# A change to a kernel

A Trainium2 kernel in raw Bass. Each change is traced through the code before it is run; then its result is given, and at the end why.

## The inputs

From the reference program:

~~~python
D_MODEL = 1024
BATCH = 1
SEQ = 256
DEPTH = 1
N_MEM = 256
D_MIX = D_MODEL
D_MLSTM = D_MIX // 2
N_MLSTM_HEADS = 4
MLSTM_HEAD_DIM = D_MLSTM // N_MLSTM_HEADS
MLSTM_CHUNK = 128
CONV_WIDTH = 5
D_GMLP = D_MIX - D_MLSTM
N_GMLP_GROUPS = 4
GMLP_GROUP_DIM = D_GMLP // N_GMLP_GROUPS
GMLP_CHUNK = 128
N_GATES = 4 * N_MLSTM_HEADS
PROJ_COLS = 4 * D_MLSTM + N_GATES + 2 * D_GMLP
N_XATTN_HEADS = 4
XATTN_HEAD_DIM = D_MODEL // N_XATTN_HEADS
N_EXPERT_GROUPS = 4
EXPERTS_PER_GROUP = 8
N_EXPERTS = N_EXPERT_GROUPS * EXPERTS_PER_GROUP
TOP_K_IN_GROUP = 2
D_EXPERT = D_MODEL // 2
MOE_BLOCK = 128
RMS_EPS = 1e-6
LN_EPS = 1e-5
NEG_INIT = -1e30
DEPTH_2 = 2
N_BRANCHES = 3
NORM_EPS = 1e-6
D_HYENA = 512
HYENA_EMB_DIM = 33
HYENA_FILTER_ORDER = 64
HYENA_FAST_DECAY_PCT = 0.3
HYENA_SLOW_DECAY_PCT = 1.5
HYENA_DECAY_TARGET = 1e-2
GLA_HEADS = 4
GLA_KEY_DIM = 512
GLA_VALUE_DIM = 512
GLA_HEAD_K = GLA_KEY_DIM // GLA_HEADS
GLA_HEAD_V = GLA_VALUE_DIM // GLA_HEADS
GLA_CHUNK = 64
def setup_inputs(seed=0):
    out = dict(first_inputs(seed))
    for name, value in second_inputs(seed + 1).items():
        if name != "x":
            out[name + "_2"] = value
    return out
def setup_inputs(seed=0):
    import zlib
    import numpy as np
    out = dict(_drawn_inputs(seed))
    spreads = {}
    factors = {'conv_b': 4.993, 'b_rg': 8.0, 'ln_v_b': 5.698}
    for name, (base, spread) in spreads.items():
        noise = np.random.default_rng([zlib.crc32(name.encode()), seed]).standard_normal(out[name].shape)
        drawn = base * np.exp(spread * noise) if base else spread * noise
        out[name] = jnp.asarray(drawn.astype(out[name].dtype))
    for name, factor in factors.items():
        out[name] = (out[name] * factor).astype(out[name].dtype)
    return out
~~~

## The kernel

This version passes the check below. Parts that the changes do not touch are left out, as marked.

~~~python
import concourse.bass as bass
from concourse import mybir
import contextlib
import numpy as np
F32 = mybir.dt.float32
F32R = mybir.dt.float32r
BF16 = mybir.dt.bfloat16
I32 = mybir.dt.int32
ALU = mybir.AluOpType
ACT = mybir.ActivationFunctionType
AX = mybir.AxisListType
T = 256
# ... lines 13 to 17 left out
GROUPS = 16
UNITS_PER_GROUP = 12
U_B2 = U_MOE + GROUPS * UNITS_PER_GROUP
# ... lines 21 to 40 left out
CON = {}
_n = 0
for _name, _w in [("ident", 128), ("ones", 128), ("le", 128), ("ge", 128), ("lt", 128),
                  ("mf", 128), ("mb", 128), ("onehot", 512), ("iota", 64), ("cf", 130), ("cb", 130),
                  ("m1", 128), ("m2", 64), ("edge", 64), ("lrone", 1)]:
    CON[_name] = _n
    _n += _w
N_CON = _n
def constants():
# ... lines 50 to 52 left out
    def put(name, a):
        c[:a.shape[0], CON[name]:CON[name] + a.shape[1]] = a
    put("ident", (s == t).astype(np.float32))
    put("ones", np.ones((128, 128), np.float32))
    put("le", (s <= t).astype(np.float32))
# ... lines 58 to 65 left out
    put("iota", np.broadcast_to(np.arange(64, dtype=np.float32)[None], (128, 64)))
    le = (s <= t).astype(np.float32)
    cf = np.concatenate([le - le[:, 63:64], le[:, 63:64], 1.0 - le[:, 63:64]], axis=1)
# ... lines 69 to 73 left out
    for a in (0, 64):
        m1[a:a + 64, a:a + 64] = le[:64, :64]
# ... lines 76 to 107 left out
class Signal:
    def __init__(self, nc, name, step=1):
        self.sem, self.step, self.n, self.at, self.known = nc.alloc_semaphore(name), step, 0, {}, False
    def up(self, *event):
        self.n += self.step
        if event:
            assert self.at.setdefault(event, self.n) == self.n, (self.sem.name, event)
        return self.sem, self.step
# ... lines 116 to 119 left out
    def now(self):
        return self.sem, self.n
class Port:
    def __init__(self, engine=None):
        self.engine, self.met, self.chunk = engine, {}, 0
    def wait_ge(self, sem, value):
        if self.met.get(sem.name, 0) < value:
            self.met[sem.name] = value
            if self.engine:
                self.engine.wait_ge(sem, value)
    def then_inc(self, sem, step):
        return self
    def matmul(self, *a, **k):
        return self.engine.matmul(*a, **k) if self.engine else self
    def transpose(self, *a):
        return self.engine.transpose(*a) if self.engine else self
    def activation(self, *a, **k):
        return self.engine.activation(*a, **k) if self.engine else self
# ... lines 138 to 141 left out
    def tensor_scalar(self, *a):
        return self.engine.tensor_scalar(*a) if self.engine else self
    def scalar_tensor_tensor(self, *a):
        return self.engine.scalar_tensor_tensor(*a) if self.engine else self
    def tensor_copy(self, *a):
        return self.engine.tensor_copy(*a) if self.engine else self
# ... lines 148 to 173 left out
BASE = 16896
# ... lines 175 to 185 left out
CON_WIDTH = {"iota": 64, "onehot": 512, "cf": 130, "cb": 130, "m2": 64, "edge": 64, "lrone": 1}
# ... lines 187 to 196 left out
def homes():
# ... lines 198 to 206 left out
    assert u == U_B2 + R
# ... lines 208 to 210 left out
class Region:
    def __init__(self, nc, start, end):
        self.nc, self.o, self.end = nc, start, end
    def __call__(self, name, shape, dt=F32, keep=True):
# ... lines 215 to 220 left out
        assert self.o <= self.end, (name, self.o, self.end)
        return t
class Memory:
    def __init__(self, nc):
        def at(name, shape, off, dt=F32):
            return nc.alloc_sbuf_tensor_at(name, shape, dt, offset=off)
        fix = Region(nc, BASE, 229344)
        self.X = fix("X", [128, 2, 1024])
        HA_AT = fix.o
        self.HA = fix("HA", [128, 8, 256], F32R)
        LA_AT = fix.o
        self.LA = fix("LA", [128, 8, 256], F32R)
        HB_AT = fix.o
        self.HB = fix("HB", [128, 8, 256], F32R)
        LB_AT = fix.o
        self.LB = fix("LB", [128, 8, 256], F32R)
# ... lines 237 to 242 stand in the diff
        self.JNK = fix("JNK", [128, 2, 512], BF16)
        self.DIAG = fix("DIAG", [128, 2, 128])
        self.RING = fix("RING", [128, R, 2048], keep=False)
        self.RINGL = fix("RINGL", [128, R, 2048], F32R)
        Z, ZEND = fix.o, fix.end
        self.P = [nc.alloc_psum_tensor(f"P{i}", [128, 512], F32) for i in range(8)]
        z = Region(nc, Z, ZEND)
# ... lines 250 to 275 left out
        self.DN = z("DN", [128, 4])
        self.QX = at("QX", [128, 4, 256], Z + 16384)
        self.PX = at("PX", [128, 2, 2, 256], Z + 28672)
        self.PTX = at("PTX", [128, 2, 256], Z + 32768)
        K1_AT = ZEND - 8192
        WF_AT = Z + 34816
        WR_AT = WF_AT + 16384
        assert WR_AT + 8192 <= K1_AT - 8192
# ... lines 284 to 298 stand in the diff
        self.HF = z("HF", [128, 2, 2, 512])
        self.HBI = z("HBI", [1, 512])
        self.XTMP = z("XTMP", [128, 512])
        self.W3 = z("W3", [64, 1024])
        assert z.o == WR_AT
        self.ZP = z("ZP", [33, 256])
        self.W1 = z("W1", [33, 64])
# ... lines 306 to 330 left out
        assert WF_AT + 4096 + 16384 <= K1_AT - 8192
# ... lines 332 to 382 left out
        assert SM_AT + 8192 <= K1_AT
# ... lines 384 to 402 left out
        self.free = {b: [] for b in range(8)}
        self.bank = {}
        self.held = set()
        self.turn, self.misc = 0, 0
    def con(self, name, a=0, b=None, p=128):
        c = CON[name]
# ... lines 409 to 417 left out
    def next_bank(self, event, hold=False):
        while self.turn % 4 in self.held:
            self.turn += 1
        b = self.turn % 4
        self.turn += 1
        if hold:
            self.held.add(b)
        self.bank[event] = b
# ... lines 426 to 430 left out
    def begin(self):
        self.free = {b: [] for b in range(8)}
        self.held = set()
        self.turn, self.misc = 0, 0
def plain(ap):
    return ap.bitcast(F32)
# ... lines 437 to 441 left out
class Signals:
    def __init__(self, nc):
        self.every = []
        def signal(name, step=1):
# ... lines 446 to 450 left out
        self.turn = signal("turn")
        self.product = signal("product")
        self.gathered = signal("gathered")
        self.combined = signal("combined")
        self.gen_p = signal("gen_p")
        self.hi = signal("hi")
        self.square = signal("square")
# ... lines 458 to 460 left out
        self.evac = signal("evac")
# ... lines 462 to 468 left out
        self.scale = signal("scale")
        self.norm_lo = signal("norm_lo")
        self.act_lo = signal("act_lo")
        self.drain = signal("drain")
# ... lines 473 to 499 left out
def hi_half(e, m, s, c):
# ... lines 501 to 503 left out
    elif c >= B2:
# ... lines 505 to 510 left out
def lo_half(e, m, s, c):
    e.wait_ge(*s.hi[c])
    e.tensor_tensor(m.lo(c), m.raw(c), plain(m.hi(c)), ALU.subtract).then_inc(*s.lo_of(c).up(c))
# ... lines 514 to 517 left out
def square(e, m, s, x, column, scale, *event, width=512):
    n = s.square.n
    e.wait_ge(s.square.sem, n - 1)
    e.activation(m.JNK[:, n % 2 if n > 1 else 0, 0:width], x, ACT.Square, bias=0.0, scale=scale,
                 accum_out=column).then_inc(*s.square.up(*event))
def mean_square(e, m, s, tag, t, n):
    square(e, m, s, m.X[:, t, n * 512:(n + 1) * 512], m.SM[:, 200 + 2 * t + n:201 + 2 * t + n], (1.0 / D) ** 0.5, tag, t, n)
# ... lines 525 to 537 left out
    e.activation(y, y, ACT.Exp, scale=-0.5).then_inc(*s.root.up(tag, t))
# ... lines 539 to 544 left out
    e.scalar_tensor_tensor(a, y, mean, y, ALU.mult, ALU.mult).then_inc(*s.rstd.up("step", tag, t))
# ... lines 546 to 552 left out
def rstd_diagonal(e, m, s, tag, t, before=None):
# ... lines 554 to 569 left out
        m.free[b] = [(s.norm_lo, (tag, t, 4 * i + 3))]
# ... lines 571 to 576 left out
def norm_lo(e, m, s, tag, hi, lo, gain, t, i):
    ta = slice(t * 128, (t + 1) * 128)
    e.wait_ge(*s.norm_hi[tag, t, 4 * i + 3])
    for q in range(4):
        k = 4 * i + q
        e.scalar_tensor_tensor(lo[:, k, ta], m.P[4 + 2 * t + i][:, q * 128:(q + 1) * 128], m.par(gain, k),
                               plain(hi[:, k, ta]), ALU.mult, ALU.subtract).then_inc(*s.norm_lo.up(tag, t, k))
# ... lines 584 to 606 left out
    m.free[b] = [freed]
# ... lines 608 to 659 left out
        m.free[b] = [freed(1)]
def stream_tile(e, m, s, c0, j, t, a, freed, pairs=(0, 1, 2, 3)):
# ... lines 662 to 667 left out
    elif j == 3:
        p.then_inc(*s.stream.up("t0", c0 + j))
    if j == 3:
        m.free[b] = [freed]
# ... lines 672 to 711 left out
        e.tensor_tensor(v, v, m.LNG[:, :], ALU.mult).then_inc(*s.gained.up("mult", t))
# ... lines 713 to 715 left out
def tensor_mixer(e, m, s):
# ... lines 717 to 751 left out
    p.then_inc(*s.turn.up("columns"))
    m.free[7] = [(s.drain, ("columns",))]
# ... lines 754 to 783 left out
    y = Operand(m.HA, m.LA, lambda k, t: (s.act_hi, ("y", k)), lambda k, t: (s.act_lo, ("y", k)))
# ... lines 785 to 795 left out
def tensor_scores(e, m, s, h):
# ... lines 797 to 806 left out
    m.free[4] = [(s.drain, ("weights", h))]
# ... lines 808 to 814 left out
    m.free[5] = [(s.drain, ("exponents", h))]
def tensor_numerators(e, m, s, h):
# ... lines 817 to 825 left out
    m.free[b] = [(s.evac, ("caug", h))]
    e.wait_ge(*s.drain["weights", h])
# ... lines 828 to 833 left out
    m.free[6] = [(s.drain, ("outs", h))]
# ... lines 835 to 838 left out
    m.free[7] = [(s.drain, ("inters", h))]
# ... lines 840 to 845 left out
def tensor_heads(e, m, s, p_):
# ... lines 847 to 854 left out
    p.then_inc(*s.turn.up("heads", p_))
    m.free[b] = [(s.act_lo, ("y", 2 * p_ + 1))]
# ... lines 857 to 869 left out
    m.free[b] = [(s.drain, ("gmlp", 2 * half + 1))]
def scalar_mixer(e, m, s):
# ... lines 872 to 899 left out
    for t, landed in enumerate((s.mem0_in, s.mem1_in)):
        for n in range(2):
            e.wait_ge(*landed[0])
            square(e, m, s, m.MEM[:, t, n * 512:(n + 1) * 512], m.SM[:, 200 + 2 * t + n:201 + 2 * t + n],
# ... lines 904 to 928 left out
    e.activation(rt, rt, ACT.Exp, scale=-1.0).then_inc(*s.func.up("exp f"))
# ... lines 930 to 945 left out
    e.activation(rt, rt, ACT.Exp, scale=-1.0).then_inc(*s.func.up("row scales"))
# ... lines 947 to 1031 left out
    bank = m.P[m.bank[QK_CHUNK[i]]]
# ... lines 1033 to 1055 left out
    e.activation(y, y, ACT.Exp, scale=-0.5).then_inc(*s.func.up("root", *tag))
def scalar_weights(e, m, s, h):
    e.wait_ge(*s.drain["exponents", h])
    e.activation(m.MN[:, h % 2, :], m.MN[:, h % 2, :], ACT.Exp).then_inc(*s.func.up("weights", h))
# ... lines 1060 to 1075 left out
def scalar_head_square(e, m, s, h):
    e.wait_ge(*s.drain["out", h])
    for t in range(2):
        square(e, m, s, m.HS[:, t, h * 128:(h + 1) * 128], m.SM[:, 4 + h * 2 + t:5 + h * 2 + t], 1.0, "head", h, t, width=128)
def scalar_heads(e, m, s, p):
    e.wait_ge(*s.turn["heads", p])
# ... lines 1082 to 1090 left out
def vector_mixer(e, m, s):
# ... lines 1092 to 1096 left out
    e.wait_ge(*s.square["mix", 0, 0])
# ... lines 1098 to 1108 left out
    e.wait_ge(*s.square["mix", 1, 0])
# ... lines 1110 to 1120 left out
    for t in range(2):
        e.wait_ge(*s.square["mem", t, 1])
# ... lines 1123 to 1140 left out
    e.scalar_tensor_tensor(m.FG[:, :, :], m.FG[:, :, :], 0.0, m.RT1[:, :, :], ALU.min, ALU.subtract).then_inc(*s.vec.up("lf"))
# ... lines 1142 to 1152 left out
    e.tensor_tensor(m.IG[:, :, :], m.IG[:, :, :], m.RT1[:, :, :], ALU.subtract).then_inc(*s.vec.up("u"))
# ... lines 1154 to 1174 left out
    e.wait_ge(*s.turn["columns"])
# ... lines 1176 to 1191 left out
    for t in range(2):
        e.wait_ge(*s.vec["rstd", "ln"])
        e.tensor_scalar(m.GV[:, t, :], m.GV[:, t, :], m.SM[:, 24 + 2 * t:25 + 2 * t], m.SM[:, 2 + t:3 + t],
                        ALU.subtract, ALU.mult).then_inc(*s.vec.up("centred", t))
# ... lines 1196 to 1226 left out
def vector_square(e, m, s, t):
    e.tensor_tensor_reduce(m.JNK[:, 1, :], m.X[:, t, 512:1024], m.X[:, t, 512:1024], 1.0 / D, 0.0, ALU.mult, ALU.add,
                           m.SM[:, 201 + 2 * t:202 + 2 * t]).then_inc(*s.square_v.up(t))
def vector_norm_root(e, m, s, tag, t, before):
    e.wait_ge(*s.square[tag, t, 1])
# ... lines 1232 to 1234 left out
def vector_conv(e, m, s, i):
    out = m.QK[:, i, :]
    e.wait_ge(*s.evac["qk", i])
    for j in (0, 1, 3, 4):
        if j:
            e.wait_ge(*s.conv.now)
# ... lines 1241 to 1252 left out
def vector_weights(e, m, s, h):
# ... lines 1254 to 1270 left out
    e.wait_ge(*s.func["weights", h])
# ... lines 1272 to 1274 left out
    p.then_inc(*s.drain.up("weights", h))
# ... lines 1276 to 1294 left out
def vector_head_norm(e, m, s, p):
    ss = m.SM[:, 4 + 4 * p:8 + 4 * p]
    e.wait_ge(*s.square["head", 2 * p + 1, 1])
# ... lines 1298 to 1307 left out
def vector_heads(e, m, s, p):
    e.wait_ge(*s.act_hi["y", 2 * p + 1])
    for q in (2 * p, 2 * p + 1):
        e.scalar_tensor_tensor(m.LA[:, q, :], m.P[m.bank["heads", p]][:, (q % 2) * 256:(q % 2) * 256 + 256],
                               m.par("g_head", q), plain(m.HA[:, q, :]), ALU.mult, ALU.subtract).then_inc(*s.act_lo.up("y", q))
def vector_gated(e, m, s, half):
# ... lines 1314 to 1318 left out
    for g in (2 * half, 2 * half + 1):
        e.wait_ge(*s.act_hi["y", 4 + g])
        e.tensor_tensor(m.LA[:, 4 + g, :], m.GU[:, g, :], plain(m.HA[:, 4 + g, :]),
                        ALU.subtract).then_inc(*s.act_lo.up("y", 4 + g))
# ... lines 1323 to 1326 left out
def sync_attend(e, m, s, A):
# ... lines 1328 to 1347 left out
    e.wait_ge(*s.act_lo["att", 7])
# ... lines 1349 to 1360 left out
def tensor_attend(e, m, s):
# ... lines 1362 to 1371 left out
    m.free[b] = [(s.drain, ("bias",))]
# ... lines 1373 to 1383 left out
    att = Operand(m.HB, m.LB, lambda k, t: (s.act_hi, ("att", k)), lambda k, t: (s.act_lo, ("att", k)))
    step = lambda j: stream_rows(e, m, s, (57, 58, 59, 60), j, att, lambda t: (s.drain, ("attended", t, 0)))
# ... lines 1386 to 1409 left out
    m.free[b] = [(s.evac, ("att exp", h))]
def tensor_att_turn(e, m, s, h):
# ... lines 1412 to 1418 left out
    p.then_inc(*s.turn.up("att", h))
    m.free[6] = [(s.drain, ("att turned", h))]
def tensor_att_out(e, m, s, h):
# ... lines 1422 to 1430 left out
    m.free[7] = [(s.act_lo, ("att", 2 * h + 1))]
# ... lines 1432 to 1475 left out
def scalar_att_exp(e, m, s, h):
    sm = m.SM[:, 160 + 8 * (h % 2):168 + 8 * (h % 2)]
    e.wait_ge(*s.vec["att max", h])
    if h > 1:
        e.wait_ge(*s.turn["att", h - 2])
    for t in range(2):
        p = e.activation(m.PX[:, h % 2, t, :], m.P[4 + h % 2][:, t * 256:(t + 1) * 256], ACT.Exp, bias=sm[:, 2 + t:3 + t],
                         scale=XS, accum_out=sm[:, 4 + t:5 + t])
# ... lines 1484 to 1489 left out
def vector_attend(e, m, s):
# ... lines 1491 to 1510 left out
    e.tensor_tensor(m.WRL[:, :, :], m.WR[:, :, :], plain(m.WRH[:, :, :]), ALU.subtract).then_inc(*s.vec.up("wrl"))
# ... lines 1512 to 1521 left out
    e.wait_ge(*s.square["moe", 0, 1])
# ... lines 1523 to 1545 left out
def vector_att_turn(e, m, s, h):
    e.wait_ge(*s.turn["att", h])
# ... lines 1548 to 1550 left out
def vector_att_out(e, m, s, h):
    e.wait_ge(*s.act_hi["att", 2 * h + 1])
    for k in range(2):
        e.tensor_tensor(m.LB[:, 2 * h + k, :], m.P[7][:, k * 256:(k + 1) * 256], plain(m.HB[:, 2 * h + k, :]),
                        ALU.subtract).then_inc(*s.act_lo.up("att", 2 * h + k))
def tensor_route_lower(e, m, s):
    for t in range(2):
        e.wait_ge(*s.drain["attended", t, 0])
    for i in range(2):
# ... lines 1560 to 1567 left out
        p.then_inc(*s.turn.up("route", i))
        m.free[b] = [(s.act_lo, ("route", 2 * i + 1))]
def tensor_route_upper(e, m, s, t):
    e.wait_ge(*s.drain["attended", t, 1])
    for i in range(2):
# ... lines 1573 to 1578 left out
        p.then_inc(*s.turn.up("route", t, i))
        m.free[b] = [(s.act_lo, ("route", 5 + 2 * i, t))]
def tensor_route(e, m, s):
    b = m.next_bank("logits")
    assert b != 1
# ... lines 1584 to 1587 left out
    for k in range(8):
        if k < 4:
            hi, lo = m.RXH[:, k, :], m.RXL[:, k, :]
            e.wait_ge(*s.act_lo["route", k])
        else:
# ... lines 1593 to 1595 left out
            for t in range(2):
                e.wait_ge(*s.act_lo["route", k, t])
# ... lines 1598 to 1602 left out
    m.free[b] = [(s.evac, ("logits",))]
# ... lines 1604 to 1608 left out
    p.then_inc(*s.turn.up("logits"))
# ... lines 1610 to 1616 left out
    e.matmul(m.P[1][:, 192:224], m.ONB[:, :], m.MB[:, 1, :], start=False, stop=True).then_inc(*s.product.up("places"))
    m.free[1] = [(s.count, ("ready",))]
def scalar_route_lower(e, m, s):
    for i in range(2):
        e.wait_ge(*s.turn["route", i])
# ... lines 1622 to 1627 left out
def scalar_route_upper(e, m, s, t, q):
    k = 4 + q
    e.wait_ge(*s.turn["route", t, 1])
# ... lines 1631 to 1652 left out
def gpsimd_route(e, m, s):
# ... lines 1654 to 1659 left out
    e.tensor_tensor(m.NLO[:, 1, :], m.XN[:, :], plain(m.NHI[:, 1, :]), ALU.subtract).then_inc(*s.gained.up("moe"))
# ... lines 1661 to 1671 left out
def vector_route_lower(e, m, s):
    for i in range(2):
        for q in range(2):
            k = 2 * i + q
            e.wait_ge(*s.act_hi["route", 2 * i + 1])
            e.scalar_tensor_tensor(m.RXL[:, k, :], m.P[4 + i][:, q * 256:(q + 1) * 256], m.par("g_moe", k),
                                   plain(m.RXH[:, k, :]), ALU.mult, ALU.subtract).then_inc(*s.act_lo.up("route", k))
def vector_route_upper(e, m, s, t, q):
    k, ta = 4 + q, slice(t * 128, (t + 1) * 128)
    e.wait_ge(*s.act_hi["route", 5 + q // 2 * 2, t])
    e.scalar_tensor_tensor(m.RUL[:, q, ta], m.P[6 - 2 * t + q // 2][:, (q % 2) * 128:(q % 2) * 128 + 128],
                           m.par("g_moe", k), plain(m.RUH[:, q, ta]), ALU.mult, ALU.subtract).then_inc(*s.act_lo.up("route", k, t))
# ... lines 1684 to 1688 left out
def numbered(e, m, s, rest, tag):
    shape = list(rest.shape)
    io = m.con("iota", 0, shape[2]).unsqueeze(1).broadcast_to(shape)
# ... lines 1692 to 1696 left out
def one_hot(e, m, s, rest, index, hot, tag):
    shape = list(rest.shape)
    io = m.con("iota", 0, shape[2]).unsqueeze(1).broadcast_to(shape)
    e.wait_ge(*s.vec["first", tag])
    e.tensor_tensor(hot, io, spread(index, *shape), ALU.is_equal).then_inc(*s.vec.up("hot", tag))
def vector_route(e, m, s):
    e.wait_ge(*s.square["moe", 1, 1])
# ... lines 1704 to 1709 left out
    e.scalar_tensor_tensor(m.NLO[:, 0, :], m.X[:, 0, :], m.SM[:, 12:13], plain(m.NHI[:, 0, :]), ALU.mult,
                           ALU.subtract).then_inc(*s.norm_lo.up("moe", 0))
    e.wait_ge(*s.turn["logits"])
# ... lines 1713 to 1734 left out
    e.tensor_tensor(tmg, groups, spread(gm, 128, 2, 4), ALU.subtract).then_inc(*s.vec.up("group gaps"))
# ... lines 1736 to 1751 left out
    e.wait_ge(*s.product["places"])
    e.wait_ge(*s.vec["not chosen"])
    e.tensor_tensor(g32(1), m.P[1][:, 128:192].rearrange("p (t c) -> p t c", t=2), g32(1), ALU.add).then_inc(*s.vec.up("places"))
def vector_route_weights(e, m, s):
    max1, max2, ohg, tmg, tm = (route_small(m, 4, 8 * i, 8) for i in range(5))
    pt, qd, w1, w2 = (route_row(m, 3, 2 * i + 2)[:, 2 * i:2 * i + 2] for i in range(4))
    one, two, weights = route_32(m, ONE), route_32(m, TWO), route_32(m, 5)
    e.tensor_tensor(tm, max2, max1, ALU.subtract).then_inc(*s.vec.up("gaps"))
# ... lines 1760 to 1776 left out
    for t in range(2):
        e.tensor_scalar(weights[:, t, :], one[:, t, :], w1[:, t:t + 1], None, ALU.mult).then_inc(*s.vec.up("weight 1", t))
        e.wait_ge(*s.vec["weight 1", t])
        e.scalar_tensor_tensor(weights[:, t, :], two[:, t, :], w2[:, t:t + 1], weights[:, t, :], ALU.mult,
                               ALU.add).then_inc(*s.vec.up("weight", t))
    e.wait_ge(*s.vec["weight", 1])
    e.scalar_tensor_tensor(route_32(m, 2), route_32(m, 1), float(CAP), weights, ALU.is_ge, ALU.mult).then_inc(*s.vec.up("left over"))
# ... lines 1784 to 1788 left out
def sync_experts(e, m, s, A):
    e.wait_ge(*s.product["places"])
    e.wait_ge(*s.vec["places"])
# ... lines 1792 to 1816 left out
def tensor_experts(e, m, s):
    tensor_prepare(e, m, s, 0, 2)
    tensor_prepare(e, m, s, 0, 3)
    for g in range(GROUPS):
        G = g // 2 + 1
        for kp in range(4):
            tensor_products(e, m, s, g, 0, kp)
            if g == 0 and kp < 3:
                tensor_prepare(e, m, s, 0, 4 + kp)
            elif g and G < GROUPS // 2 and kp % 2:
                tensor_prepare(e, m, s, G, (6 if g % 2 else 1) + kp // 2)
            elif kp % 2 == 0:
                tensor_filter(e, m, s, *filter_step(g, kp // 2))
        for kp in range(4):
            tensor_products(e, m, s, g, 1, kp)
            if g == 0:
                tensor_prepare(e, m, s, *((0, 7), (0, 8), (1, 1), (1, 2))[kp])
            elif G < GROUPS // 2 and kp % 2 and not (g % 2 and kp == 3):
                tensor_prepare(e, m, s, G, (8 if g % 2 else 3) + kp // 2)
            elif kp % 2 == 0:
                tensor_filter(e, m, s, *filter_step(g, 2 + kp // 2))
# ... lines 1838 to 1840 left out
        elif g < GROUPS - 1:
# ... lines 1842 to 1848 left out
        p.then_inc(*s.turn.up("hidden", g))
        m.free[b] = [(s.evac, ("hidden", g))]
        if g % 2 == 0 and G < GROUPS // 2:
# ... lines 1852 to 1856 left out
        if g == GROUPS - 2:
            tensor_combine(e, m, s, g)
            tensor_general(e, m, s)
def tensor_prepare(e, m, s, G, step):
    if step in (2, 3, 4, 5):
# ... lines 1862 to 1873 left out
        p.then_inc(*s.gathered.up(G, q))
        m.free[b] = [(s.drain, ("xt", G, q))]
    if step in (7, 8):
        b = m.next_misc(("swt", G, step - 7))
        e.wait_ge(*s.vec["slot weights", G])
        for sig, event in m.free[b]:
            e.wait_ge(*sig[event])
# ... lines 1881 to 1887 stand in the diff
    e.wait_ge(*s.landed[m.home[u]][u])
    e.wait_ge(*s.drain["xt", G, kp])
    for sig, event in m.free[which]:
        e.wait_ge(*sig[event])
    for q in range(2):
        k = 2 * kp + q
        for x in range(2):
            c = (g % 2) * 128 + x * 64
            p = e.matmul(m.P[which][x * 64:(x + 1) * 64, :], m.XT[:, r, k, c:c + 64],
                         w[:, x * 1024 + q * 512:x * 1024 + q * 512 + 512], start=k == 0, stop=k == 7)
    p.then_inc(*s.unit.up(u))
    if kp == 3:
        m.free[which] = [(s.drain, ("hidden", g))] if which else [(s.evac, ("silu", g))]
def tensor_down(e, m, s, g, k):
    u = first_unit(g) + 8 + k
    w = m.slot[m.home[u]]
    e.wait_ge(*s.landed[m.home[u]][u])
    e.wait_ge(*s.evac["hidden", g])
    for n in range(2):
        for sig, event in m.free[2 + n]:
            e.wait_ge(*sig[event])
        for x in range(2):
            p = e.matmul(m.P[2 + n][x * 64:(x + 1) * 64, :], m.HT[:, k, x * 64:(x + 1) * 64],
# ... lines 1911 to 1932 stand in the diff
        b = m.next_misc(("sine", l, i))
        if i == 0:
            e.wait_ge(*s.hw1_in[l])
            e.wait_ge(*s.zpos_in[0])
        else:
            e.wait_ge(*s.hw2_in[l])
            e.wait_ge(*s.func["sine", l, 0])
# ... lines 1940 to 1943 left out
        m.free[b] = [(s.drain, ("sine", l, i))]
# ... lines 1945 to 1953 left out
        m.free[b] = [(s.drain, ("taps", l, t, n))]
# ... lines 1955 to 1968 left out
        m.free[b] = [(s.evac, ("filter", l, kind, h))]
# ... lines 1970 to 1977 left out
        m.free[b] = [(s.drain, ("gain", n))]
def scalar_experts(e, m, s):
# ... lines 1980 to 1982 left out
    for g in range(GROUPS):
        G = g // 2 + 1
# ... lines 1985 to 1987 left out
        if g % 2 and G < GROUPS // 2:
# ... lines 1989 to 1991 left out
        if g % 2 and G < GROUPS // 2:
# ... lines 1993 to 1996 left out
        if g:
            e.wait_ge(*s.turn["hidden", g - 1])
        e.activation(m.GS[:, :], m.P[0][:, :], ACT.Silu).then_inc(*s.evac.up("silu", g))
        e.wait_ge(*s.turn["hidden", g])
        if g:
            e.wait_ge(*s.unit[first_unit(g) - 1])
        e.activation(m.HT[:, :, :], m.P[m.bank["hidden", g]][:, :].rearrange("p (k s) -> p k s", k=4),
                     ACT.Copy).then_inc(*s.evac.up("hidden", g))
        scalar_filter(e, m, s, *filter_step(g, 4))
        scalar_filter(e, m, s, *filter_step(g, 5))
# ... lines 2007 to 2021 stand in the diff
        e.activation(m.FA[:, :], m.FA[:, :], ACT.Sin).then_inc(*s.func.up("sine", l, i - 6))
    if 22 <= i < 26:
        kind, h = (i - 22) // 2, i % 2
        e.wait_ge(*s.product["filter", l, kind, h])
        e.wait_ge(*s.unit[first_unit(7)])
        e.activation((m.K1 if l else m.K0W)[:, kind, h, :], m.P[m.bank["spectrum", l, kind, h]][:, :],
                     ACT.Copy).then_inc(*s.evac.up("filter", l, kind, h))
def gpsimd_experts(e, m, s):
    gpsimd_general(e, m, s)
    e.wait_ge(*s.evac["filter", 0, 1, 1])
    e.wait_ge(*s.combined[GROUPS - 2, 1, 1])
    e.tensor_copy(m.K0[:, :, :, :], m.K0W[:, :, :, :]).then_inc(*s.gained.up("filter"))
def vector_experts(e, m, s):
    vector_prepare(e, m, s, 0, 1)
    most = route_row(m, 6, 1)
    e.tensor_reduce(most, m.P[1][:, 192:224], AX.X, ALU.max).then_inc(*s.count.up("most"))
    e.wait_ge(*s.count["most"])
    e.tensor_copy(m.CNT[:, 0:1], most).then_inc(*s.count.up("ready"))
    for step in (2, 3, 4, 5):
        vector_prepare(e, m, s, 0, step)
# ... lines 2042 to 2047 stand in the diff
        for which in range(2):
# ... lines 2049 to 2056 stand in the diff
        if g == 0:
            vector_prepare(e, m, s, 1, 3)
            vector_prepare(e, m, s, 1, 4)
        elif g < GROUPS - 1:
            vector_combine(e, m, s, g - 1)
        if g % 2 == 0 and G < GROUPS // 2:
            vector_prepare(e, m, s, G, 5)
        vector_filter(e, m, s, *filter_step(g, 4))
        vector_filter(e, m, s, *filter_step(g, 5))
# ... lines 2066 to 2072 stand in the diff
def vector_prepare(e, m, s, G, step):
    pair = slice(4 * G, 4 * G + 4)
    if step == 1:
        e.wait_ge(*s.vec["places"])
        e.wait_ge(*s.gained["moe"])
        if G:
            e.wait_ge(*s.gathered[G - 1, 3])
            e.wait_ge(*s.vec["slot weights", G - 1])
        for t in range(2):
            p = e.tensor_tensor(m.SS[:, t, :].rearrange("p (e c) -> p e c", e=4),
                                m.con("iota").unsqueeze(1).broadcast_to([128, 4, 64]),
                                spread(route_32(m, 1)[:, t, pair], 128, 4, 64), ALU.is_equal)
        p.then_inc(*s.vec.up("slots", G))
    if step in (2, 3, 4, 5):
        q = step - 2
        e.wait_ge(*s.gathered[G, q])
        if G > 1:
            e.wait_ge(*s.unit[first_unit(2 * G - 3) + 7])
        if G % 2:
            e.wait_ge(*s.unit[39])
        e.tensor_tensor(m.XT[:, G % 2, 2 * q:2 * q + 2, :], m.P[m.bank["xt", G, q]][:, :].rearrange("p (k s) -> p k s", k=2),
                        spread(m.PARS[:, PAR["g_moe"] + 2 * q:PAR["g_moe"] + 2 * q + 2], 128, 2, 256),
                        ALU.mult).then_inc(*s.drain.up("xt", G, q))
    if step == 6:
        if G:
            e.wait_ge(*s.turn["swt", G - 1, 1])
        e.wait_ge(*s.vec["weight", 1])
        e.wait_ge(*s.vec["slots", G])
# ... lines 2101 to 2106 stand in the diff
            vector_combine_part(e, m, s, g, t, n)
def vector_combine_part(e, m, s, g, t, n):
    v = m.X[:, t, n * 512:(n + 1) * 512]
    e.wait_ge(*s.combined[g, t, n])
    e.tensor_tensor(v, m.P[m.bank["combined", g, t, n]][:, :], v, ALU.add).then_inc(*s.drain.up("moe", g, t, n))
def vector_filter(e, m, s, l, i):
    if 0 <= i < 7 or 8 <= i < 15:
# ... lines 2114 to 2142 left out
    if i in (20, 21):
# ... lines 2144 to 2151 left out
        e.tensor_tensor(m.HF[:, 1, t, :], m.HF[:, 0, t, :], m.HF[:, 1, t, :], ALU.subtract).then_inc(*s.vec.up("odd", l, t))
# ... lines 2153 to 2159 left out
def sync_general(e, m, s, A):
    e.wait_ge(*s.count["ready"])
    with e.overflow(m.CNT[0:1, 0:1], CAP):
        e.wait_ge(*s.combined[GROUPS - 2, 1, 1])
# ... lines 2164 to 2173 left out
def tensor_general(e, m, s):
    e.wait_ge(*s.count["ready"])
    with e.overflow(m.CNT[0:1, 0:1], CAP):
        e.wait_ge(*s.drain["moe", GROUPS - 2, 1, 1])
# ... lines 2178 to 2227 left out
def vector_general(e, m, s):
    e.wait_ge(*s.count["ready"])
    with e.overflow(m.CNT[0:1, 0:1], CAP):
        e.wait_ge(*s.combined[GROUPS - 2, 1, 1])
        e.wait_ge(*s.evac["filter", 1, 1, 1])
        e.wait_ge(*s.gained["moe"])
        for t in range(2):
            p = e.tensor_tensor(m.XN2[:, t, :], plain(m.NHI[:, t, :]), plain(m.NLO[:, t, :]), ALU.add)
# ... lines 2236 to 2290 left out
def sync_end(e, m, s, A):
# ... lines 2292 to 2296 left out
    e.wait_ge(*s.out.now)
# ... lines 2298 to 2308 left out
        m.free[b] = [(s.norm_lo, ("raw " + tag, t, 4 * i + 3))]
def tensor_between(e, m, s):
    g = GROUPS - 1
# ... lines 2312 to 2316 left out
def tensor_layer(e, m, s, l):
    mix, ffn = f"mix{l}", f"ffn{l}"
# ... lines 2319 to 2321 left out
    for t in range(2):
        for j in range(4):
            if (t, j) == (0, 3 if l else 1):
                if l:
                    raw_turn(e, m, s, "mix1", 1, [(s.resid, (0, 1, 1, n)) for n in range(2)])
                else:
                    raw_turn(e, m, s, "mix0", 1, [(s.drain, ("moe", GROUPS - 1, 1, n)) for n in range(2)])
            stream_tile(e, m, s, chunk("v"), j, t, raw, (s.evac, ("vv", l, t)))
    step = lambda j: stream_rows(e, m, s, range(chunk("g"), chunk("g") + 4), j, raw, lambda t: (s.evac, ("go", l, t)))
# ... lines 2331 to 2361 left out
    gate = lambda which, i: stream_t(e, m, s, chunk(which, 3 * (i // 2) + i % 2), a, (s.evac, ("sigmoid", l, which, i)))
    pool = Operand(m.PH, m.PL, lambda k, t: (s.act_hi, ("pool", l, k)), lambda k, t: (s.act_lo, ("pool", l, k)))
    gla = Operand(m.GH, m.GL, lambda k, t: (s.act_hi, ("gla", l, k)), lambda k, t: (s.act_lo, ("gla", l, k)))
    hy = Operand(m.HH, m.HL, lambda k, t: (s.act_hi, ("hy", l, k)), lambda k, t: (s.act_lo, ("hy", l, k)))
    branch = lambda which, x, p: stream_t(e, m, s, chunk(which, 3 * p + 2), x,
                                          (s.merged if which == "pb" else s.drain, (l, which, p)), kt=4, parts=2)
# ... lines 2368 to 2394 left out
    y = Operand(m.HB, m.LB, lambda k, t: (s.act_hi, ("merged", l, k)), lambda k, t: (s.act_lo, ("merged", l, k)))
# ... lines 2396 to 2416 left out
            stream_tile(e, m, s, chunk("ffn"), j, t, raw, (s.evac, ("bn", l, t)))
# ... lines 2418 to 2427 left out
    for t, j in ((0, 0), (0, 1), (0, 2), (1, 0), (0, 3), (1, 1), (1, 2), (1, 3)):
# ... lines 2429 to 2434 left out
        elif j == 3:
# ... lines 2436 to 2438 left out
def tensor_pool(e, m, s, l):
    for i in range(2):
# ... lines 2441 to 2448 left out
        m.free[6 + i] = [(s.act_lo, ("pool", l, 2 * i + 1))]
# ... lines 2450 to 2458 left out
        m.free[b] = [(s.drain, ("decay", l, t, d))]
# ... lines 2460 to 2469 left out
        m.free[b] = [(s.evac, ("gla k", l, h, d))]
def tensor_gla_scores(e, m, s, l, h):
# ... lines 2472 to 2477 left out
    p.then_inc(*s.turn.up("gla k", l, h))
# ... lines 2479 to 2490 left out
    m.free[4] = [(s.drain, ("gla scores", l, h))]
# ... lines 2492 to 2498 left out
    m.free[5] = [(s.evac, ("gla state", l, h))]
def tensor_gla_out(e, m, s, l, h):
    hc = slice(h * 128, (h + 1) * 128)
    for t in range(2):
        e.wait_ge(*s.vec["gla weights", l, h])
# ... lines 2504 to 2511 left out
def tensor_gla_turn(e, m, s, l):
    e.wait_ge(*s.vec["zv", l, 11])
    for t in range(2):
# ... lines 2515 to 2518 left out
        p.then_inc(*s.turn.up("zv", l, t))
        m.free[4 + t] = [(s.evac, ("zv", l, t))]
    for i in range(2):
# ... lines 2522 to 2528 left out
        p.then_inc(*s.turn.up("gla", l, i))
        m.free[6 + i] = [(s.act_lo, ("gla", l, 2 * i + 1))]
# ... lines 2531 to 2540 left out
        m.free[b] = [(s.drain, ("spectrum", l, h, kind))]
# ... lines 2542 to 2553 left out
def tensor_ffn_turn(e, m, s, l, t):
    e.wait_ge(*s.evac["bn", l, t])
    for i in range(4):
# ... lines 2557 to 2562 left out
        if t and i % 2:
            p.then_inc(*s.turn.up("bt", l, i // 2))
            m.held.discard(b)
            m.free[b] = [(s.evac, ("bt", l, i // 2))]
def tensor_down_tile(e, m, s, l, i, t):
    c, ta = down_chunk(l, i), slice(t * 128, (t + 1) * 128)
    for n in range(2):
# ... lines 2570 to 2576 left out
        e.wait_ge(*s.act_lo["ffn", l, i])
# ... lines 2578 to 2596 left out
def scalar_layer(e, m, s, l):
    mix, ffn = f"mix{l}", f"ffn{l}"
    chunk = lambda name, i=0: chunk_of(l, name, i)
    before = (l - 1, 1)
    hi_until(e, m, s, chunk("g", 2))
    scalar_raw(e, m, s, mix, "mix_pre1" if l else "gfin", 1)
    if l == 0:
        for t in range(2):
            for n in range(2):
                e.wait_ge(*s.drain["moe", GROUPS - 1, t, n])
# ... lines 2607 to 2668 left out
        e.activation(v, v, ACT.Exp, scale=-1.0).then_inc(*s.func.up("exp decay", l, t))
# ... lines 2670 to 2673 left out
    for h in range(4):
        qe, ke = ((m.QE, m.KE), (m.QE2, m.KE2))[h % 2]
        for d in range(2):
# ... lines 2677 to 2680 left out
            e.wait_ge(*s.act_lo["pool", l, 3])
# ... lines 2682 to 2684 left out
        e.wait_ge(*s.turn["gla k", l, h])
# ... lines 2686 to 2700 left out
    for t in range(2):
        for h in range(4):
            p = e.activation(m.CVT4[:, 4 * t + h, :], m.P[6 + t][:, h * 128:(h + 1) * 128], ACT.Square,
                             accum_out=m.SM[:, 4 + 4 * t + h:5 + 4 * t + h])
# ... lines 2705 to 2709 left out
    for t in range(2):
        e.wait_ge(*s.turn["zv", l, t])
        e.activation(m.ZVN[:, t, :], m.P[4 + t][:, :], ACT.Copy).then_inc(*s.evac.up("zv", l, t))
    for i in range(2):
        e.wait_ge(*s.turn["gla", l, i])
# ... lines 2715 to 2721 left out
    for i in range(2):
        e.wait_ge(*s.drain["wave", l, i])
        e.wait_ge(*s.turn["gla", l, 1])
# ... lines 2725 to 2764 left out
    for i in range(22):
        c, r = up_chunk(l, i), i % 2
        hi_until(e, m, s, c + 5)
        if i == 0:
            for j in range(2):
                e.wait_ge(*s.turn["bt", l, j])
# ... lines 2771 to 2784 left out
        if i > 1:
            e.wait_ge(*s.act_lo["ffn", l, i - 2])
# ... lines 2787 to 2810 left out
def scalar_beside(e, m, s, l, n):
    if n > 2:
        scalar_hyena(e, m, s, l, n - 3)
    elif n == 1:
# ... lines 2815 to 2832 left out
    bank = m.P[m.bank[c]]
# ... lines 2834 to 2843 left out
def scalar_gate(e, m, s, l, which, i):
    p = i // 2
    c = chunk_of(l, which, 3 * p + i % 2)
    hi_until(e, m, s, c + 5)
    e.wait_ge(*s.stream[c])
    if p > 1:
        e.wait_ge(*s.merged[l, which, p - 2])
    elif which != "pb":
        e.wait_ge(*s.merged[l, "pb" if which == "gb" else "gb", p + 2])
    e.activation(m.GSB[:, p % 2, i % 2, :], m.P[m.bank[c]][:, 0:256], ACT.Sigmoid).then_inc(*s.evac.up("sigmoid", l, which, i))
def scalar_post(e, m, s, l, w, t, n, bank):
    square(e, m, s, bank[:, :], m.SM[:, 224 + 2 * t + n:225 + 2 * t + n], (1.0 / D) ** 0.5, f"post{l}{w}", t, n)
def scalar_ffn_root(e, m, s, l, t):
    for n in range(2):
        e.wait_ge(*s.resid[l, 0, t, n])
        mean_square(e, m, s, f"ffn{l}", t, n)
    rstd_root(e, m, s, f"ffn{l}", t)
def gpsimd_between(e, m, s):
    lo_half(e, m, s, B2)
    lo_half(e, m, s, B2 + 3)
def gpsimd_layer(e, m, s, l):
# ... lines 2865 to 2871 stand in the diff
    for c in low:
        if c >= chunk_of(l, "g"):
            lo_half(e, m, s, c)
    e.wait_ge(*s.stream[chunk_of(l, "g", 3)])
    e.memset(m.QPC[:, :, :], 0.0).then_inc(*s.cleared_p.up("QPC", l, 0))
    for g in range(4):
        n, step, src = 272, 1, m.PXP[:, g, :]
# ... lines 2879 to 2894 left out
    for h in range(2):
        e.wait_ge(*s.vec["spectrum", l, h])
        e.tensor_tensor(m.YY[:, 0, h, :], m.YY[:, 0, h, :], m.TMP[:, 0, :], ALU.subtract).then_inc(*s.waved.up("y", l, h, 0))
# ... lines 2898 to 2908 left out
def vector_between(e, m, s):
    g = GROUPS - 1
# ... lines 2911 to 2924 left out
def vector_post(e, m, s, l, w, t, n, bank):
    e.wait_ge(*s.square[f"post{l}{w}", t, n])
# ... lines 2927 to 2929 left out
def vector_post_tile(e, m, s, l, w, t, bank):
    tag = f"post{l}{w}"
    e.wait_ge(*s.square[tag, t, 1])
# ... lines 2933 to 2944 left out
def vector_layer(e, m, s, l):
    mix, ffn = f"mix{l}", f"ffn{l}"
# ... lines 2947 to 2951 left out
    for t in range(2):
        e.wait_ge(*s.square[mix, t, 1])
# ... lines 2954 to 2982 left out
    for g in range(4):
        e.wait_ge(*s.act_hi["pool", l, g // 2 * 2 + 1])
        e.scalar_tensor_tensor(m.PL[:, g, :], m.P[6 + g // 2][:, (g % 2) * 256:(g % 2) * 256 + 256],
                               m.par(f"pool_s{l}", g), plain(m.PH[:, g, :]), ALU.mult,
                               ALU.subtract).then_inc(*s.act_lo.up("pool", l, g))
# ... lines 2988 to 3014 left out
    for h in range(4):
        e.wait_ge(*s.act_hi["gla", l, h // 2 * 2 + 1])
        e.scalar_tensor_tensor(m.GL[:, h, :], m.P[6 + h // 2][:, (h % 2) * 256:(h % 2) * 256 + 256], m.par(f"gla_norm{l}"),
                               plain(m.GH[:, h, :]), ALU.mult, ALU.subtract).then_inc(*s.act_lo.up("gla", l, h))
# ... lines 3019 to 3026 left out
    for i in range(2):
# ... lines 3028 to 3030 left out
        for c in (2 * i, 2 * i + 1):
            e.wait_ge(*s.act_hi["hy", l, c])
            e.tensor_tensor(m.HL[:, c, :], m.X0[:, c, :], plain(m.HH[:, c, :]), ALU.subtract).then_inc(*s.act_lo.up("hy", l, c))
    vector_branch(e, m, s, l, "gb", 2)
    vector_branch(e, m, s, l, "gb", 3)
    for p in range(4):
        vector_branch(e, m, s, l, "hb", p)
        e.wait_ge(*s.stream[chunk("gb", 11)])
        for k in (2 * p, 2 * p + 1):
            e.wait_ge(*s.act_hi["merged", l, k])
            e.tensor_tensor(m.LB[:, k, :], m.MG[:, p, (k % 2) * 256:(k % 2) * 256 + 256], plain(m.HB[:, k, :]),
                            ALU.subtract).then_inc(*s.act_lo.up("merged", l, k))
# ... lines 3043 to 3060 left out
    for i in range(22):
        c, r = up_chunk(l, i), i % 2
        lo_until(e, m, s, c + 5)
        for j in (0, 2):
            e.wait_ge(*(s.conv.now if j else s.evac["up", l, i]))
# ... lines 3066 to 3078 left out
        e.tensor_tensor(m.FL[:, i % 4, :], m.GEL[:, r, :], plain(m.FH[:, i % 4, :]),
                        ALU.subtract).then_inc(*s.act_lo.up("ffn", l, i))
# ... lines 3081 to 3094 left out
def vector_final_norm(e, m, s):
    for t in range(2):
        e.wait_ge(*s.square["final", t, 1])
# ... lines 3098 to 3113 left out
def vector_pool(e, m, s, l, g):
    x = m.PXP[:, g, 8:264]
    e.wait_ge(*s.pooled[l, g])
    e.scalar_tensor_tensor(x, pool_window(m, g), 1.0 / (2 << g), x, ALU.mult, ALU.subtract).then_inc(*s.vec.up("pooled", l, g))
# ... lines 3118 to 3122 left out
def vector_hyena(e, m, s, l, i):
# ... lines 3124 to 3126 left out
    for j in (0, 2):
        if j:
            e.wait_ge(*s.conv.now)
# ... lines 3130 to 3157 left out
def vector_gla_weights(e, m, s, l, h):
# ... lines 3159 to 3167 left out
    p.then_inc(*s.vec.up("gla weights", l, h))
def vector_branch(e, m, s, l, which, p):
    c = chunk_of(l, which, 3 * p + 2)
# ... lines 3171 to 3173 left out
    e.wait_ge(*s.evac["sigmoid", l, which, 2 * p + 1])
    if which == "pb":
        e.tensor_tensor(m.MG[:, p, :], m.P[m.bank[c]][:, :], g, ALU.mult).then_inc(*s.merged.up(l, which, p))
        return
    e.tensor_tensor(g, m.P[m.bank[c]][:, :], g, ALU.mult).then_inc(*s.drain.up(l, which, p))
    e.wait_ge(*s.drain[l, which, p])
    e.tensor_tensor(m.MG[:, p, :], m.MG[:, p, :], g, ALU.add).then_inc(*s.merged.up(l, which, p))
# ... lines 3181 to 3233 left out
def program(nc, A):
# ... lines 3235 to 3257 left out
    assert all(sig.n == sig.total for sig in s.every)
def host_arrays(I):
# ... lines 3260 to 3292 left out
    for g in range(GROUPS):
# ... lines 3294 to 3301 left out
        at = lambda n: c0 + L_AT[n]
# ... lines 3303 to 3322 left out
        up, dn = I["ffn_w_up_2"][l], kt(I["ffn_w_down_2"][l])
# ... lines 3324 to 3388 left out
~~~

## The check

Each version is built for the chip and then run in the instruction-level simulator with its race detector on. The run must end, and the outputs must be finite and agree with the reference within bounds. A version can fail by a data race, a semaphore race, a deadlock, NaN or inf, wrong values, a read of memory that it has not written, or a refusal by the build. The simulator fills memory that was never written with NaN and refuses most reads of bytes that still belong to an earlier tile.

## Change 1, to the kernel above

~~~diff
--- before.py
+++ after.py
@@ -237,6 +237,7 @@
         WH_AT = fix.o
         self.WH = fix("WH", [128, NH, 1024], F32R)
         self.PARS = fix("PARS", [128, N_PAR])
+        CONS_AT = fix.o
         self.CONS = fix("CONS", [128, N_CON])
         self.SM = fix("SM", [128, 240])
         self.CNT = fix("CNT", [128, 8], I32)
@@ -284,15 +285,17 @@
         z = Region(nc, Z, K1_AT - 8192)
         XT_AT = z.o
         self.XT = z("XT", [128, 2, 8, 256])
-        self.SWT = z("SWT", [128, 2, 2, 256])
+        self.ST = z("ST", [128, 2, 2, 256], F32R)
         GS_AT = z.o
         self.GS = z("GS", [128, 512])
         self.HT = z("HT", [128, 4, 128])
-        self.YS = z("YS", [128, 1024])
+        self.YSH = z("YSH", [128, 1024], F32R)
         self.SS = z("SS", [128, 2, 256], F32R)
         self.SW = z("SW", [128, 2, 256])
         self.RS = z("RS", [128, 7, 64])
         self.MB = z("MB", [128, 2, 32], BF16)
+        self.YSL = at("YSL", [128, 1024], CONS_AT + 4 * CON["le"], F32R)
+        assert CON["le"] + 1024 <= CON["iota"]
         assert z.o <= WF_AT
         z.o = WF_AT
         self.GF2 = z("GF2", [128, 1024], keep=False)
@@ -1881,7 +1884,7 @@
         for t in range(2):
             p = e.transpose(m.P[b][:, t * 128:(t + 1) * 128], m.SW[:, t, (step - 7) * 128:(step - 6) * 128], m.con("ident"))
         p.then_inc(*s.turn.up("swt", G, step - 7))
-        m.free[b] = [(s.evac, ("swt", G, step - 7))]
+        m.free[b] = [(s.evac, ("weights", G, step - 7)), (s.drain, ("places", G, step - 7))]
 def tensor_products(e, m, s, g, which, kp):
     G, r, u = g // 2, (g // 2) % 2, first_unit(g) + 4 * which + kp
     w = m.slot[m.home[u]]
@@ -1911,22 +1914,22 @@
                          w[:, x * 1024 + n * 512:x * 1024 + n * 512 + 512], start=k == 0, stop=k == 3)
     p.then_inc(*s.unit.up(u))
     if k == 3:
-        m.free[2], m.free[3] = [(s.evac, ("y", g))], [(s.drain, ("y", g))]
+        m.free[2], m.free[3] = [(s.drain, ("y", g, 0))], [(s.drain, ("y", g, 1))]
 def tensor_combine(e, m, s, g):
     for t in range(2):
         for n in range(2):
             tensor_combine_part(e, m, s, g, t, n)
 def tensor_combine_part(e, m, s, g, t, n):
     b = m.next_misc(("combined", g, t, n))
-    e.wait_ge(*s.evac["swt", g // 2, g % 2])
-    if n:
-        e.wait_ge(*s.drain["y", g])
-    else:
-        e.wait_ge(*s.evac["y", g])
+    place = m.ST[:, (g // 2) % 2, g % 2, t * 128:(t + 1) * 128]
+    e.wait_ge(*s.drain["places", g // 2, g % 2])
+    e.wait_ge(*s.evac["y", g, n])
     for sig, event in m.free[b]:
         e.wait_ge(*sig[event])
-    e.matmul(m.P[b][:, :], m.SWT[:, (g // 2) % 2, g % 2, t * 128:(t + 1) * 128], m.YS[:, n * 512:(n + 1) * 512],
-             start=True, stop=True).then_inc(*s.combined.up(g, t, n))
+    e.matmul(m.P[b][:, :], place, m.YSH[:, n * 512:(n + 1) * 512], start=True, stop=False)
+    e.wait_ge(*s.drain["y", g, n])
+    e.matmul(m.P[b][:, :], place, m.YSL[:, n * 512:(n + 1) * 512], start=False,
+             stop=True).then_inc(*s.combined.up(g, t, n))
     m.free[b] = [(s.drain, ("moe", g, t, n))]
 def tensor_filter(e, m, s, l, i):
     if i in (0, 8):
@@ -2007,15 +2010,25 @@
         e.wait_ge(*s.unit[first_unit(g) + 11])
         if g:
             e.wait_ge(*s.combined[g - 1, 1, 1])
-        e.activation(m.YS[:, 0:512], m.P[2][:, :], ACT.Copy).then_inc(*s.evac.up("y", g))
+        e.wait_ge(*s.evac["weights", g // 2, g % 2])
+        for n in range(2):
+            e.activation(m.YSH[:, n * 512:(n + 1) * 512], m.P[2 + n][:, :], ACT.Copy,
+                         scale=slot_weight(m, g)).then_inc(*s.evac.up("y", g, n))
         if g == GROUPS - 2:
             scalar_general(e, m, s)
+def slot_weight(m, g):
+    c = 184 + 2 * ((g // 2) % 2) + g % 2
+    return m.SM[:, c:c + 1]
 def scalar_prepare(e, m, s, G, step):
     h = step - 7
     e.wait_ge(*s.turn["swt", G, h])
+    e.wait_ge(*s.square.now)
+    if G:
+        e.wait_ge(*s.evac["weights", G - 1, h])
     if G > 1:
-        e.wait_ge(*s.combined[2 * G - 3, 1, 1])
-    e.activation(m.SWT[:, G % 2, h, :], m.P[m.bank["swt", G, h]][:, 0:256], ACT.Copy).then_inc(*s.evac.up("swt", G, h))
+        e.wait_ge(*s.drain["y", 2 * G - 4 + h, 1])
+    e.activation(m.JNK[:, h, 0:256], m.P[m.bank["swt", G, h]][:, 0:256], ACT.Copy,
+                 accum_out=slot_weight(m, 2 * G + h)).then_inc(*s.evac.up("weights", G, h))
 def scalar_filter(e, m, s, l, i):
     if i in (6, 14):
         e.wait_ge(*s.vec["sine", l, i - 6])
@@ -2042,6 +2055,8 @@
     vector_route_weights(e, m, s)
     vector_prepare(e, m, s, 0, 6)
     vector_prepare(e, m, s, 1, 1)
+    vector_prepare(e, m, s, 0, 7)
+    vector_prepare(e, m, s, 0, 8)
     vector_prepare(e, m, s, 1, 2)
     for g in range(GROUPS):
         G = g // 2 + 1
@@ -2049,8 +2064,10 @@
             for kp in range(4):
                 if kp % 2 == 0:
                     vector_filter(e, m, s, *filter_step(g, 2 * which + kp // 2))
-                elif g and G < GROUPS // 2 and (g % 2 == 0 or (which, kp) == (0, 1)):
-                    vector_prepare(e, m, s, G, 6 if g % 2 else 1 + 2 * which + kp // 2)
+                elif g and G < GROUPS // 2 and g % 2 == 0:
+                    vector_prepare(e, m, s, G, 1 + 2 * which + kp // 2)
+                elif g and G < GROUPS // 2 and (which, kp) != (0, 3):
+                    vector_prepare(e, m, s, G, {(0, 1): 6, (1, 1): 7, (1, 3): 8}[which, kp])
         e.wait_ge(*s.evac["silu", g])
         e.wait_ge(*s.unit[first_unit(g) + 7])
         e.tensor_tensor(m.GS[:, :], m.P[1][:, :], m.GS[:, :], ALU.mult).then_inc(*s.drain.up("hidden", g))
@@ -2066,7 +2083,11 @@
         e.wait_ge(*s.unit[first_unit(g) + 11])
         if g:
             e.wait_ge(*s.combined[g - 1, 1, 1])
-        e.tensor_copy(m.YS[:, 512:1024], m.P[3][:, :]).then_inc(*s.drain.up("y", g))
+        for n in range(2):
+            e.wait_ge(*s.evac["y", g, n])
+            e.scalar_tensor_tensor(m.YSL[:, n * 512:(n + 1) * 512], m.P[2 + n][:, :], slot_weight(m, g),
+                                   plain(m.YSH[:, n * 512:(n + 1) * 512]), ALU.mult,
+                                   ALU.subtract).then_inc(*s.drain.up("y", g, n))
         if g == GROUPS - 2:
             vector_combine(e, m, s, g)
             vector_general(e, m, s)
@@ -2101,6 +2122,13 @@
         e.tensor_tensor(m.SW[:, :, :].rearrange("p t (e c) -> p t e c", e=4),
                         plain(m.SS[:, :, :]).rearrange("p t (e c) -> p t e c", e=4),
                         spread(route_32(m, 5)[:, :, pair], 128, 2, 4, 64), ALU.mult).then_inc(*s.vec.up("slot weights", G))
+    if step in (7, 8):
+        h = step - 7
+        e.wait_ge(*s.turn["swt", G, h])
+        if G > 1:
+            e.wait_ge(*s.combined[2 * G - 4 + h, 1, 1])
+        e.tensor_scalar(m.ST[:, G % 2, h, :], m.P[m.bank["swt", G, h]][:, 0:256], 0.0, None,
+                        ALU.is_gt).then_inc(*s.drain.up("places", G, h))
 def vector_combine(e, m, s, g):
     for t in range(2):
         for n in range(2):
@@ -2865,7 +2893,7 @@
     low = [c for c in sorted(LOW_ON_POOL) if chunk_of(l, "v") <= c < chunk_of(l, "ffn")]
     tail = [c for c in sorted(LOW_ON_POOL) if c >= chunk_of(1, "v") and c < chunk_of(1, "g")] if l == 0 else []
     e.wait_ge(*(s.stream[chunk_of(0, "ffn", 61)] if l else s.unit[U_B2 - 1]))
-    e.wait_ge(*(s.act_lo["ffn", 0, 21] if l else s.drain["y", GROUPS - 1]))
+    e.wait_ge(*(s.act_lo["ffn", 0, 21] if l else s.drain["y", GROUPS - 1, 1]))
     e.memset(m.ATT[:, :, :], 0.0).then_inc(*s.cleared_p.up("ATT", l))
     e.memset(m.PXP[:, :, 0:8], 0.0)
     e.memset(m.PXP[:, :, 264:272], 0.0).then_inc(*s.cleared_p.up("PXP", l))
~~~

### Trace

1. Hunks in order.
 - `CONS_AT` records an offset.
 - `SWT` becomes `ST` (F32R, same shape), and `YS` becomes `YSH` (F32R).
 - New `YSL` [128,1024] F32R lies inside `CONS`, from column `CON["le"]`.
 - The free list of a "swt" bank becomes `evac["weights",G,h]` plus `drain["places",G,h]`.
 - `free[2]`/`free[3]` become `drain["y",g,0]` and `drain["y",g,1]`.
 - The combine becomes two matmuls, `place` × `YSH` then `place` × `YSL`.
 - ScalarE writes both halves of `YSH`, scaled by `slot_weight`. `scalar_prepare` now sums the swt bank into SM columns 184..187, with its main output to `JNK`.
 - VectorE gains steps 7 and 8: called for G=0 before the loop, later at `(1,1)` and `(1,3)` of odd g.
 - VectorE writes `YSL`. Step 7/8 reads the swt bank and writes `ST`.
 - The gpsimd wait is renamed to `drain["y",15,1]`.

2. Space. `le` starts at 128+128 = 256. `YSL` covers columns 256..1279, and `iota` starts at 256+5*128+512 = 1408. The assertion 1280 <= 1408 holds. The bytes hold `le, ge, lt, mf, mb` and 384 columns of `onehot`. `ident`, `ones`, `iota`, `cf`, `cb`, `m1` are outside. Whether the later layers read a covered constant, and whether `Region` rounds its offset before placing `CONS`, lies in left-out lines. `ST` and `YSH` keep the old sizes: 2*2*256*4 = 8192 and 4096 bytes.

3. Arithmetic. A swt bank holds slots on partitions and 256 tokens along the free dimension. Each slot has at most one chosen token, so the sum over 256 columns is that token's weight. `is_gt 0.0` gives 1 at that token if the weight is positive. `YSH` takes P*w rounded, and `YSL` takes P*w - YSH. The two matmuls add to the placed row. Both operands are F32R, and the second uses `start=False` on the bank the first just opened, with no other tensor instruction between. The values agree with the old product.

4. Does YSH/YSL reuse hold? ScalarE waits `combined[g-1,1,1]` before writing `YSH`. TensorE reached that only after `drain["y",g-1,0]` and `drain["y",g-1,1]`, which follow VectorE's reads of `YSH`. VectorE waits the same `combined` before `YSL`. For g=0 the previous readers of the CONS columns visible here are the earlier phases, and `unit[first_unit(0)+11]` follows them on TensorE. Ordered for those lines.

5. Banks 2 and 3: ScalarE reads `P[2+n]`. VectorE starts after `e.wait_ge(*s.evac["y", g, n])`. While VectorE reads bank 2, ScalarE may read bank 3, a different bank. TensorE overwrites after `drain["y",g,n]`, which implies both readers. No overlap.

6. Slot weight columns. G writes column 184+2*(G%2)+h. The former tenant is G-2, read for group 2G-4+h. ScalarE waits `drain["y",2G-4+h,1]`. G=2, h=1 needs `drain["y",1,1]`, made in iteration 1, while this prepare runs at g=3. The reads for g wait `evac["weights",g//2,g%2]`, and VectorE gets that through `evac["y",g,n]`. `JNK` is guarded by `square.now` and by `evac["weights",G-1,h]`. Other users of SM 184..187 are not printed.

7. Could the new VectorE steps deadlock? For G=0, TensorE does (0,4), (0,5), (0,6) in the first product loop, then (0,7), (0,8) at kp=0,1 of the second. It needs `xt(0,*)` drains and "slot weights" 0, all issued by VectorE before its (0,7). For g=3, G=2: TensorE does 6 at (0,1), 7 at (0,3), 8 at (1,1). VectorE does 6 at (0,1), 7 at (1,1), 8 at (1,3). Each VectorE wait is on a turn signal that TensorE issues no later in the schedule. `combined[2G-4+h,1,1]` = `combined[0..1]` is done by then: `combined[1]` precedes `y(2)`, which VectorE finished at g=2. Last trip, g=13, G=7: waits `combined[10]` and `combined[11]`, also past. No cycle appears.

8. `ST` reuse: `combined[2G-4+h,1,1]` is the last read of slot G-2, h. The combine waits `drain["places",g//2,g%2]`. Closed.

9. The swt bank now has two readers. Is anything between them? ScalarE: `e.wait_ge(*s.turn["swt", G, h])`, then `square.now`, then for G>0 `evac["weights", G-1, h]`, then for G>1 `drain["y", 2G-4+h, 1]`, then `e.activation(m.JNK[:, h, 0:256], m.P[m.bank["swt", G, h]][:, 0:256], ...)`. VectorE: `e.wait_ge(*s.turn["swt", G, h])`, then for G>1 `combined[2G-4+h,1,1]`, then `e.tensor_scalar(m.ST[...], m.P[m.bank["swt", G, h]][:, 0:256], ...)`.
 - Neither waits for `evac["weights",G,h]` or `drain["places",G,h]`. TensorE's free list joins those two, but only afterwards.
 - G=0, h=0: VectorE sits on `turn["swt",0,0]` before its loop, since TensorE issues that only in the second product loop. ScalarE waits for the same increment, plus squares of its own from earlier. One increment releases both onto the same 256 columns, all 128 partitions, of one bank.

10. Does a read against a read count? The Trainium skill's PSUM page says ScalarE and VectorE on one bank and quadrant at once raise `PSUM_COLLISION`, reads against reads included, and that colliding readers mostly get wrong data; the hardware does not arbitrate. The surrounding code treats it so: `vector_heads` waits `act_hi["y", 2 * p + 1]`, the later half of the bank, before even reading the first half; `norm_lo` waits `norm_hi[tag, t, 4 * i + 3]`; `vector_route_lower` waits `act_hi["route", 2 * i + 1]`. Those waits keep two readers off one bank.

11. Could another order separate them? The exact call sites of `scalar_prepare` are left out. On the VectorE side nothing printed between `turn["swt",0,0]` and the read comes from ScalarE after its read, and for G=1 neither side has a wait on the other. On ScalarE's side, an order would need its unseen call to follow `drain["places", G, h]` or a later VectorE signal; the printed waits in `scalar_prepare` contain none. The suspicion stands.

12. Weighing. The first and clearest fault is the pair of unordered reads of `P[bank["swt",0,0]]` by ScalarE and VectorE, met in group 0 and repeated for every G and h. Constants overlaid by `YSL` and unseen SM columns are lesser, unprovable risks met later. The forecast is a PSUM bank conflict reported as a data race.

Verdict before the run: it fails with a data race (chance of passing: 12 in 100).

### Result

The version failed with a data race.

~~~text
PsumBankConflict: PSUM bank conflict (core 0): Activation READ(P5) and the earlier DVE READ(P5) both use PSUM bank 5, partitions 0-31, and nothing orders them: the earlier instruction is DVE instruction #409 and engine Activation is only synchronized with DVE instructions through #406.
Prior Instruction I-4479 : DVE TensorScalarPtr wait:S[turn]>=15 out=[dt.float32r@ST_94_set:[[1024, 128], [1, 256]]] in=[dt.float32@P5_set:[[512, 128], [1, 256]], 0] op0=AluOpType.is_gt reverse0=False op1=AluOpType.bypass reverse1=False apply_transpose=False is_tensor_scalar_addr=False is_scalar_tensor_tensor=False is_tensor_tensor_scan=False negate_second_output=False  update:S[drain]++1
Current Instruction I-1702 : ACT Activation wait:S[square]>=22 out=[dt.bfloat16@JNK_59_set:[[1024, 128], [1, 256]], dt.float32@SM_57_set+184:[[240, 128], [1, 1]]] in=[dt.float32@P5_set:[[512, 128], [1, 256]], 0, 1, 0] func=ActivationFunctionType.Copy  update:S[evac]++1
~~~

## Trying a fix

Step 9 found it: P5 is the bank of turn["swt",0,0], DVE #409 is the is_gt read, and ACT is synchronized only through #406. One reader must wait for the other; VectorE following evac["weights",G,h] covers every G and h and matches vector_heads.

~~~diff
--- before.py
+++ after.py
@@ -2128,4 +2128,5 @@
         if G > 1:
             e.wait_ge(*s.combined[2 * G - 4 + h, 1, 1])
+        e.wait_ge(*s.evac["weights", G, h])
         e.tensor_scalar(m.ST[:, G % 2, h, :], m.P[m.bank["swt", G, h]][:, 0:256], 0.0, None,
                         ALU.is_gt).then_inc(*s.drain.up("places", G, h))
~~~

The wait puts VectorE's read after ScalarE's completed read. For (0,0), ScalarE's known DVE progress, #406, precedes the blocked #409, so that wait closes no cycle. For odd g, a cycle would need ScalarE's left-out prepare calls to follow a filter step that VectorE issues after its own step 7 or 8; that is unlikely. The overlay of CONS by YSL remains the larger unseen risk. A pass is expected. Chance of passing: 80 in 100.

The patched version passed the check.

The pass confirms that the added wait orders the two reads and meets no deadlock; the patched version was not run on a chip. The forecast's "unlikely" guessed at left-out prepare calls. The patch cures the fault and keeps the whole change, giving up only the overlap of the two reads. A wait for `drain["places", G, h]` before ScalarE's `activation` is another place to mend, not tried.

## Why change 1 failed

The rule that decides the case stands on the Trainium skill's PSUM page: two engines may not use one bank × quadrant at once, read against read included. Before the change the `swt` copy into `SWT` on ScalarE was the bank's single reader, so the wait on TensorE's `turn` and the free list were enough.

A run on a chip could go wrong: nothing arbitrates, one increment releases both reads, and colliding readers mostly return wrong data with `PSUM_COLLISION`. Not run on a chip.

The trace in hindsight. The forecast of a failure was right. Step 9 decided it, by listing the waits on both sides of the bank, and step 10 supplied the read-against-read rule. Step 2 has a wrong product: 2*2*256*4 is 4096, so `ST` takes 4096 bytes per partition, as `YSH` does; the sizes are still the old ones, and the verdict does not rest on it. Step 11 rested on left-out `scalar_prepare` call sites; the message settles it for the reported pair. Step 12's "repeated for every G and h" also leans on them and was not shown by a run. The doubts about `YSL` over `CONS` and about SM columns 184 to 187 are settled for the check, since the patched version keeps both and passes.

To carry over. When a change gives a PSUM bank × quadrant a second reader on another engine, check that one read starts only after the other has completed, by a direct wait or through a chain of waits; a shared wait on the producer, and a free list that joins both afterwards, do not order the two reads.
